# A change to a kernel

A Trainium2 kernel in raw Bass. Each change is traced through the code before it is run; then its result is given, and at the end why.

## The inputs

From the reference program:

~~~python
D_MODEL = 1024
BATCH = 1
SEQ = 256
DEPTH = 2
HEAD_DIM = 64
N_MOBA_HEADS = D_MODEL // (2 * HEAD_DIM)
N_DSA_HEADS = D_MODEL // (2 * HEAD_DIM)
MOBA_WIDTH = N_MOBA_HEADS * HEAD_DIM
DSA_WIDTH = N_DSA_HEADS * HEAD_DIM
MIX_WIDTH = MOBA_WIDTH + DSA_WIDTH
ROPE_THETA = 500000.0
ROPE_DIM = HEAD_DIM // 4
MOBA_BLOCK = 256
MOBA_TOPK = 3
MOBA_Q_CHUNK = 32
N_IDX_HEADS = 8
IDX_DIM = 64
DSA_TOPK = 256
DSA_Q_CHUNK = 64
D_FF = 2816
CONV_WIDTH = 3
NORM_EPS = 1e-6
N_MOD = 6
PROJ_WIDTH = 3 * MOBA_WIDTH + 3 * DSA_WIDTH + N_IDX_HEADS * IDX_DIM + IDX_DIM + N_IDX_HEADS
D_MIX = D_MODEL
S5_WIDTH = D_MIX // 2
S5_GROUP_CH = 16
S5_GROUPS = S5_WIDTH // S5_GROUP_CH
S5_STATE = 64
S5_CHUNK = 128
GLA_WIDTH = D_MIX - S5_WIDTH
GLA_HEADS = 4
GLA_DK = GLA_WIDTH // 2
GLA_HEAD_K = GLA_DK // GLA_HEADS
GLA_HEAD_V = GLA_WIDTH // GLA_HEADS
GLA_GATE_RANK = 16
GLA_GATE_TAU = 16.0
GLA_CHUNK = 64
IN_COLS = S5_WIDTH + 2 * GLA_DK + 2 * GLA_WIDTH + GLA_GATE_RANK
N_EXPERTS = 8
def setup_inputs(seed=0):
    out = dict(first_inputs(seed))
    for name, value in second_inputs(seed + 1).items():
        if name != "x":
            out[name + "_2"] = value
    return out
def setup_inputs(seed=0):
    import zlib
    import numpy as np
    out = dict(_drawn_inputs(seed))
    spreads = {}
    factors = {'g_post_mix': 3.225,
     'g_pre_ffn': 2.961,
     'b_conv': 3.409,
     'g_post_ffn': 4.053,
     'mod_b_2': 3.206,
     's5_lam_re_2': 64.0,
     's5_lam_im_2': 33.832,
     's5_log_dt_2': 35.912,
     's5_b_re_2': 35.408,
     's5_b_im_2': 54.616,
     's5_c_re_2': 43.696,
     's5_c_im_2': 38.544,
     's5_b_glu_2': 64.0,
     'gla_b_alpha_2': 8.0,
     'gla_head_gain_2': 5.808,
     'ln_mix_b_2': 2.721,
     'moe_b_router_2': 5.621,
     'ln_ffn_b_2': 2.839}
    for name, (base, spread) in spreads.items():
        noise = np.random.default_rng([zlib.crc32(name.encode()), seed]).standard_normal(out[name].shape)
        drawn = base * np.exp(spread * noise) if base else spread * noise
        out[name] = jnp.asarray(drawn.astype(out[name].dtype))
    for name, factor in factors.items():
        out[name] = (out[name] * factor).astype(out[name].dtype)
    return out
~~~

## The kernel

This version passes the check below. Parts that the changes do not touch are left out, as marked.

~~~python
import math
import numpy as np
import concourse.bass as bass
from concourse import mybir
F32 = mybir.dt.float32
F32R = mybir.dt.float32r
U8 = mybir.dt.uint8
ALU = mybir.AluOpType
ACT = mybir.ActivationFunctionType
AX = mybir.AxisListType
P = 128
D = 1024
S = 256
NT = S // P
KD = D // P
LAYERS = 4
NMOD = 6
HD = 64
NH = 8
ROPE = HD // 4
TOPK = S // 4
PROJ1 = 3 * NH * HD * 2 + 8 * 64 + 64 + 8
# ... lines 23 to 25 left out
CW = 256
ADA = NMOD * D // CW
AT = ADA - 1
ADA_MIX = 14
# ... lines 30 to 32 left out
REGION = 20224
SLOT = KD * CW
# ... lines 35 to 51 left out
GROUPS = FF[3] // MW
CAP = P
OVER = 32
# ... lines 55 to 63 left out
STEP = {what: j for j, what in enumerate(TURN)}
# ... lines 65 to 90 left out
    key = np.arange(S)
# ... lines 92 to 116 left out
        self.count, self.at, self.owner = {}, {}, {}
    def of(self, engine):
        return Done(self, engine)
    def until(self, *event):
        return self.sems[event[0]], self.known[event]
# ... lines 122 to 127 left out
        self.signals, self.engine, self.last = signals, engine, None
    def begin(self):
        self.before = dict(self.signals.count)
# ... lines 131 to 137 left out
        s.at[event] = s.count[name]
# ... lines 139 to 146 left out
        s.at[event] = s.count[name]
# ... lines 148 to 208 left out
def program(nc, A, out, sems, known):
    sig = Signals(sems, known)
    until, within = sig.until, sig.within
# ... lines 212 to 217 left out
    def split(ap):
        return bass.AP(parts[ap.tensor.name], ap.offset, ap.ap)
    def whole(ap):
        return split(ap).bitcast(F32)
    plan = chunk_plan()
    where = {key: i for i, (key, _) in enumerate(plan)}
    x = sb("x", NT * D).rearrange("p (t d) -> p t d", t=NT)
    xn = sb_split("xn", NT * D).rearrange("p (t d) -> p t d", t=NT)
    hT = sb_split("hT", KD * S).rearrange("p (k s) -> p k s", k=KD)
    ring = sb_split("ring", SLOTS * SLOT)
    mod_gate = sb("mod_gate", 3 * D).rearrange("p (m d) -> p m d", m=3)
# ... lines 229 to 235 left out
    rows = sb("rows", 2 * D).rearrange("p (m d) -> p m d", m=2)
    ffn_rows = sb_split("ffn_rows", 8 * S)
    hf = ffn_rows[:, 0:4 * S].rearrange("p (b s) -> p b s", b=4)
    ffn_tmp = ffn_rows[:, 4 * S:8 * S].rearrange("p (b s) -> p b s", b=4)
# ... lines 240 to 245 left out
    before = sb("before_sb", NE * NE).rearrange("p (a b) -> p a b", a=NE)
# ... lines 247 to 261 left out
    region = sb_split("region", REGION)
    class Carve:
        def __init__(self, at=0):
            self.at = at
        def __call__(self, pattern, **sizes):
            n = math.prod(sizes.values())
            v = region[:, self.at:self.at + n]
            self.at += n
            assert self.at <= REGION, self.at
# ... lines 271 to 278 stand in the diff
    idx_acc = c1("", t=NT, s=S)
    idx_work = c1("", t=NT, s=S)
    dsa_mask = c1("", t=NT, s=S)
    rope_t = c1("", v=4, t=NT, h=16, f=8)
    top8 = c1("", t=NT, n=8)
    w_idx = c1("", t=NT, n=8)
    att_nm = c1("", u=12, h=4)
# ... lines 286 to 294 stand in the diff
    eC = c2("", j=16, s=S)
    eS = c2("", j=16, s=S)
    uT = c2("", c=4, s=S)
    gqT = c2("", c=2, s=S)
    gkT = c2("", c=2, s=S)
    aT = c2("", s=S)
# ... lines 301 to 310 left out
    h_states = [(h5[:, 0, 0], h5[:, 0, 1]), (h5[:, 1, 0], h5[:, 1, 1]),
                (ffn_rows[:, 1024:1536].rearrange("p (j s) -> p j s", j=2), ffn_rows[:, 1536:2048].rearrange("p (j s) -> p j s", j=2)),
# ... lines 313 to 320 left out
    w_hi = [low("", n=SLOT), low("", n=SLOT), high("", n=SLOT), high("", n=SLOT)]
# ... lines 322 to 329 left out
    scT = ffn_rows[:, 0:1024].rearrange("p (b j c i) -> p b j c i", b=2, j=2, c=2)
# ... lines 331 to 335 left out
    earlier = cm("", n=P)
# ... lines 337 to 366 left out
    psum = [nc.alloc_psum_tensor(f"bank{i}", [P, 512], F32)[:, :] for i in range(8)]
    bank_of = {}
# ... lines 369 to 372 left out
    def loaded(key, r=None, back=0):
        i = where[key]
        n, each = 16 * (i // SLOTS + 1), 16 * CHUNKS // SLOTS
        return sems[f"slot_loaded{i % SLOTS}"], n if r is None else r * each + n - back * each
# ... lines 377 to 382 left out
    def col(l, name, n=1, at=0):
        r = (PROW if l < 2 else PROW2)[name] + at
        b = 2 * l + r // P if l < 2 else 4 + l - 2
        return pcol[:, b, r % P:r % P + n]
# ... lines 387 to 391 left out
    def source(key, turn=None):
# ... lines 393 to 420 left out
    def chunk(key):
        _, k, n = source(key)
        return slot(key)[:, 0:k * n].rearrange("p (k n) -> p k n", k=k)
# ... lines 424 to 428 left out
        key = ("in", l, n)
        return in_hi[(PROJ_ORDER.index(n) - IN_WHOLE) % len(in_hi)].rearrange("p (k n) -> p k n", k=KD), chunk(key)
    def moe_parts(e, j):
        key = ("moe", 3, e, j)
# ... lines 433 to 437 left out
        return ("pe_used", "out", l, 3) if stage == "mix" else ("pe_used", "down", l, 0, ffn_groups(l) - 1)
# ... lines 439 to 446 left out
    with nc.Block() as block:
        @block.tensor
        def _(pe):
# ... lines 450 to 472 left out
            def ada_sum(l, part, q, first):
                key = ("ada", l, q)
                pe.wait_ge(*loaded(key))
# ... lines 476 to 480 left out
                m.then_inc(*done("pe_used", *key))
# ... lines 482 to 518 left out
            def hT_ready(l, stage):
                pe.wait_ge(*until("hT", l, stage, 2))
                pe.wait_ge(*until("hTd", l, stage, 3))
            def first_projections(l):
# ... lines 523 to 532 left out
                def hT_half(t):
                    pe.wait_ge(*until("hT", l, "t", t, 2))
                    pe.wait_ge(*until("hTd", l, "t", t, 3))
                def half(i, t):
                    n, o = first[i]
                    key = ("in", l, n)
                    pe.wait_ge(*loaded(key))
# ... lines 540 to 553 left out
            def in_tokens(l, n, among=None):
                key = ("in", l, n)
                pe.wait_ge(*loaded(key))
# ... lines 557 to 564 left out
            def in_tokens_split(l, n):
# ... lines 566 to 569 left out
                pe.wait_ge(*until("w_lo", "in", l, n))
                wh, w = in_part(l, n)
                o = bank(key, ("in_out", l, n)).rearrange("p (t n) -> p t n", t=NT)
                for t in range(NT):
                    ts = slice(t * P, (t + 1) * P)
# ... lines 575 to 577 left out
            def in_features(l, n, among, parts=(0, 1)):
# ... lines 579 to 582 left out
                if parts[0] == 0:
                    pe.wait_ge(*loaded(key))
# ... lines 585 to 616 left out
            def attention(l):
# ... lines 618 to 621 left out
                for u in range(len(UNITS1) + 2):
# ... lines 623 to 656 left out
                    if u >= 2:
                        g, t, n = UNITS1[u - 2]
                        heads = unit_heads(t, n)
                        if n == 0:
# ... lines 661 to 664 left out
                            bank_of[("o", l, g, t)] = b
                            o[g, t] = psum[b]
                        pe.wait_ge(*until("att_pT", l, u - 2))
                        for i, h in enumerate(heads):
                            for kb in range(t + 1):
                                at = (i * (t + 1) + kb) * P
                                vc = 1536 * g + 1024 + h * HD
                                m = nc.tensor.matmul(o[g, t][:, h * HD:(h + 1) * HD], att_pT[:, (u - 2) % 2, at:at + P],
                                                     proj[:, kb, vc:vc + HD], start=kb == 0, stop=kb == t)
# ... lines 674 to 676 left out
                pe.wait_ge(*until("oT_out", l, 1))
# ... lines 678 to 682 left out
                pe.wait_ge(*until("oT_out", l, 3))
            def o_transposes(l, g, among):
                for t in range(NT):
                    pe.wait_ge(*until("att_on", l, g, t))
                for b in (2 * g, 2 * g + 1):
                    transposes(("oT", l, b), ("oT_out", l, b),
                               [(i * S + t * P, xn[:, t, (2 * b + i) * P:(2 * b + i + 1) * P])
                                for i in range(2) for t in range(NT)], among)
# ... lines 691 to 707 stand in the diff
                    m.then_inc(*done("pe_used", "y", l, "mix"))
            def out_second(l):
                for n in (2, 3):
                    out_tokens(l, n, 0)
                if l < 2:
                    for n in (2, 3):
                        out_tokens(l, n, 1)
                    return
                for c in range(2):
                    for n in (2, 3):
                        pe.wait_ge(*loaded(("out", l, n)))
                        for k in range(2):
                            m = nc.tensor.matmul(y_tiles[2 + c], hT[:, 2 * n + k, P:2 * P], chunk(("out", l, n))[:, k, c * 512:(c + 1) * 512],
                                                 start=False, stop=n + k == 4, skip_group_check=True)
                        if c:
                            m.then_inc(*done("pe_used", "out", l, n))
                    if c == 0:
                        m.then_inc(*done("pe_tile", "y", l, "mix"))
            def product(o, a_hi, a_lo, b_hi, b_lo, start, stop):
                nc.tensor.matmul(o, split(a_hi), split(b_hi), start=start, stop=False, skip_group_check=True)
                nc.tensor.matmul(o, split(a_lo), split(b_hi), start=False, stop=False, skip_group_check=True)
                return nc.tensor.matmul(o, split(a_hi), split(b_lo), start=False, stop=stop, skip_group_check=True)
            def ffn(l):
                tiles = [None] * 4
                up_banks = range(3)
                def up(g):
                    keys = [("up", l, 0, g, m) for m in (0, 1)]
                    for i in range(2):
                        o = bank(("up", l, 0, 2 * g + i), ("up_out", l, 0, 2 * g + i), up_banks)
                        for m, key in enumerate(keys):
                            if i == 0:
                                pe.wait_ge(*until("w_lo", *key))
                            w, wh = chunk(key), hi_part(key)
                            for k in range(KD):
                                sl = slice(i * P, (i + 1) * P)
                                if (g, m, i, k % 2) == (0, 0, 0, 0):
                                    pe.wait_ge(*until("hT_lo", l, k // 2))
                                last = product(o[:, m * S:(m + 1) * S], wh[:, k, sl], w[:, k, sl], hT_hi[:, k, :], hT[:, k, :],
# ... lines 746 to 748 left out
                            elif i == 1:
                                last.then_inc(*done("pe_used", "up", l, g))
                def down_part(f, t, cols=(0, 1)):
                    key = ("down", l, 0, f // 2)
                    w, wh = chunk(key), hi_part(key)
                    pe.wait_ge(*until("up_out", l, 0, f))
                    ts = slice(t * P, (t + 1) * P)
                    for c in cols:
                        cs = slice(c * 512, (c + 1) * 512)
# ... lines 758 to 760 left out
                def down(g):
# ... lines 762 to 766 left out
                    last.then_inc(*done("pe_used", "down", l, 0, g))
                def last_downs(gs):
                    for t, cols in ((0, (0, 1)), (1, (0,)), (1, (1,))) if l == 2 else ((0, (0, 1)), (1, (0, 1))):
                        for g in gs:
# ... lines 771 to 773 left out
                            if t and cols[-1]:
                                last.then_inc(*done("pe_used", "down", l, 0, g))
                            elif g == gs[-1]:
                                last.then_inc(*(done("pe_tile", "y", l, "ffn") if t else done("pe_used", "y", l, "ffn")))
# ... lines 778 to 799 left out
            def mixer_two(l):
# ... lines 801 to 805 left out
                norm_tiles(l, "mix", b_turned)
# ... lines 807 to 883 left out
                def glu(b):
                    key = ("glu", l)
                    pe.wait_ge(*loaded(key))
# ... lines 887 to 895 left out
                def late_tokens(t):
                    key = ("in", l, GLA_CHUNK)
                    pe.wait_ge(*loaded(key))
# ... lines 899 to 923 left out
                for n, half in enumerate(LEVELS):
# ... lines 925 to 927 left out
                    for t in range(NT):
                        for c in range(2):
                            for par in range(2):
                                r = 64 * par
                                at = c * S + t * P
                                kk = gK[r:r + 64, (n + 1) % 2, at:at + P] if half else gkT[r:r + 64, c, t * P:(t + 1) * P]
# ... lines 934 to 961 left out
            def route():
# ... lines 963 to 966 left out
                for b in range(4):
                    pe.wait_ge(*until("hTd" if b % 2 else "hT", 3, "ffn", b))
# ... lines 969 to 986 left out
            def mixture():
# ... lines 988 to 1005 left out
                def over_products(j, n, late=False):
# ... lines 1007 to 1009 left out
                    if not late:
                        pe.wait_ge(*loaded(("moe", 3, "wide", j), n, 1))
                    if what == "down":
                        if a == 0:
                            pe.wait_ge(*until("act_chain", "over_hT", g))
# ... lines 1015 to 1044 left out
                def body(e, r):
                    now, before_ = turn_waits(e, r)
                    wide = e == "wide"
                    for j, (what, g, a) in enumerate(TURN):
# ... lines 1049 to 1061 left out
                        if what == "down":
                            for i in range(2):
                                hs = slice((2 * a + i) * P, (2 * a + i + 1) * P)
                                for c in range(2):
                                    cs = slice(c * 512, (c + 1) * 512)
# ... lines 1067 to 1093 left out
                        if j + wide in Z_AT and before_:
                            i = Z_AT[j + wide]
                            if i == 0:
                                pe.wait_ge(*until("dve_chain", "over_x"))
                                pe.wait_ge(*until("act_chain", "over_spread"))
# ... lines 1099 to 1160 left out
            norm_tiles(0, "mix")
# ... lines 1162 to 1203 left out
        def _(sp):
# ... lines 1205 to 1208 left out
            for i, (key, _) in enumerate(plan[:body]):
# ... lines 1210 to 1212 left out
                sp.dma_start(chunk(key), src).then_inc(sems[f"slot_loaded{i % SLOTS}"], 16)
            sp.wait_ge(*until("turns"))
            n = sp.value_load(turns[0:1, 0:1], min_val=NE - 2, max_val=TURNS - 2)
            with sp.Fori(0, n) as r:
                turn = sp.value_load(turns[0:1, bass.ds(r + 1, 1)], min_val=0, max_val=NE - 1)
                for c in range(CHUNKS):
# ... lines 1219 to 1222 left out
                    sp.dma_start(chunk(key), src).then_inc(sems[f"slot_loaded{(body + c) % SLOTS}"], 16)
            turn = sp.value_load(turns[0:1, TURNS - 1:TURNS], min_val=0, max_val=NE - 1)
            for c in range(CHUNKS):
# ... lines 1226 to 1228 left out
                sp.dma_start(chunk(key), src).then_inc(sems[f"slot_loaded{(body + c) % SLOTS}"], 16)
# ... lines 1230 to 1235 left out
        def _(pool):
# ... lines 1237 to 1243 left out
            def table_step(l, k, h0):
# ... lines 1245 to 1256 left out
                nc.gpsimd.tensor_tensor(oc, oc, ta, ALU.subtract).then_inc(*done("pool_chain", l, k, h0, 4))
# ... lines 1258 to 1278 left out
            def mixture():
                def body(e, r):
                    now, _ = turn_waits(e, r)
                    for j in range(CHUNKS):
                        if by_pool(j):
# ... lines 1284 to 1287 left out
                            nc.gpsimd.tensor_tensor(split(w), w, whole(hi), ALU.subtract).then_inc(*done("moe_lo_pool", j, e))
# ... lines 1289 to 1296 left out
            def rotate(l, u):
# ... lines 1298 to 1310 left out
                nc.gpsimd.tensor_tensor(h[0], h[0], p5[:, 0], ALU.subtract).then_inc(*done("pool_chain", l, "r", u, 4))
# ... lines 1312 to 1337 left out
            for l in range(LAYERS):
# ... lines 1339 to 1343 left out
                else:
                    pool.wait_ge(*until("pe_used", "down", l - 1, 0, ffn_groups(l - 1) - 1))
# ... lines 1346 to 1365 left out
        def _(act):
# ... lines 1367 to 1370 left out
            def run(out_, in_, func, *event, **kw):
                return nc.scalar.activation(out_, in_, func, **kw).then_inc(*done(*event))
# ... lines 1373 to 1381 left out
            def norm_out(l, stage):
                act.wait_ge(*until("scales", l, stage))
                scale, shift = modulation(l, stage)
                for b in (0, 2):
                    p_ = tile("norm", l, stage, b)
                    for i in range(2):
                        k = 2 * b + i
                        name = ("hT", l, stage, b) if i else ("hT_half", l, stage, b)
                        run(hT[:, k, :], p_[:, i * S:(i + 1) * S], ACT.Identity, *name,
                            scale=scale[:, k:k + 1], bias=shift[:, k:k + 1])
            def norm_halves(l):
                act.wait_ge(*until("scales", l, "mix"))
                scale, shift = modulation(l, "mix")
                for t in range(NT):
                    for b in (0, 2):
                        act.wait_ge(*until("pe_tile", "norm_t", l, t, b))
                        p_ = psum[bank_of["norm", l, "mix", b]]
                        for i in range(2):
                            k = 2 * b + i
                            name = ("hT", l, "t", t, b) if i else ("hT_half", l, "mix", t, b)
                            run(hT[:, k, t * P:(t + 1) * P], p_[:, i * S + t * P:i * S + t * P + P], ACT.Identity, *name,
                                scale=scale[:, k:k + 1], bias=shift[:, k:k + 1])
            def norm_split(l):
                act.wait_ge(*until("scales", l, "ffn"))
                scale, shift = modulation(l, "ffn")
                def high_part(b):
                    run(split(hT_hi[:, 2 * b:2 * b + 2, :]), hT[:, 2 * b:2 * b + 2, :], ACT.Copy, "hT_hi", l, b)
                for b in (0, 2):
                    p_ = tile("norm", l, "ffn", b)
                    for i in range(2):
                        k = 2 * b + i
                        run(hT[:, k, :], p_[:, i * S:(i + 1) * S], ACT.Identity, "hT_half", l, "ffn", b, i,
                            scale=scale[:, k:k + 1], bias=shift[:, k:k + 1])
# ... lines 1415 to 1440 left out
            def in_leading(l, i):
                n = PROJ_ORDER[i]
                act.wait_ge(*loaded(("in", l, n)))
# ... lines 1444 to 1446 left out
                run(split(hi), w, ACT.Copy, "w_hi", "in", l, n)
# ... lines 1448 to 1453 left out
            def mixer_one(l):
# ... lines 1455 to 1463 left out
                act.wait_ge(*(until("hT", 1, "t", 1, 2) if l else until("hT", 0, "mix", 2)))
                for b in range(4):
                    run(split(hT_hi[:, 2 * b:2 * b + 2, :]), hT[:, 2 * b:2 * b + 2, :], ACT.Copy, "hT_hi", l, "in", b)
                for i, n in enumerate(PROJ_ORDER):
# ... lines 1468 to 1470 left out
                    if i == 4:
                        for j in range(2):
                            p_ = tile("qk", l, 0, "qi", j)
                            run(qk[:, 0, 2 * j:2 * j + 2, :].rearrange("p c s -> p (c s)"), p_, ACT.Copy, "qk_out", l, "qi", j)
                        p_ = tile("kiT", l)
                        run(kiT, p_[:, 0:S], ACT.Copy, "kiT_out", l)
                    if 6 <= i < 9:
                        for t, n2 in IDX_PAIRS[i - 6]:
# ... lines 1479 to 1482 left out
                            run(idx_r[:, order % 2, :], p_, ACT.Relu, "idx_relu", l, t, n2, scale=0.125)
                for b, name in ((1, "mq"), (2, "mk")):
                    for j in range(2):
                        p_ = tile("qk", l, b, name, j)
                        run(qk[:, b, 2 * j:2 * j + 2, :].rearrange("p c s -> p (c s)"), p_, ACT.Copy, "qk_out", l, name, j,
                            scale=0.125 if b == 1 else 1.0)
                def o_squares(g, t):
                    act.wait_ge(*until("att_o", l, g, t))
                    act.wait_ge(*done.prev())
                    run(junk[:, 0:512], xn[:, t, g * 512:(g + 1) * 512], ACT.Square, "o_ssq", l, g, t,
                        accum_out=stat[:, 16 + 2 * g + t:17 + 2 * g + t])
                def o_turned(bs):
                    for b in bs:
# ... lines 1496 to 1503 stand in the diff
                            for j in range(2):
                                p_ = tile("qk", l, b, name, j)
                                run(qk[:, b, 2 * j:2 * j + 2, :].rearrange("p c s -> p (c s)"), p_, ACT.Copy, "qk_out", l, name, j,
                                    scale=0.125 if b == 0 else 1.0)
                    act.wait_ge(*until("att_max", l, u))
                    if u >= 2:
                        act.wait_ge(*until("pe_tile", "pT", l, u - 2))
                    kn = (t + 1) * P
                    heads = unit_heads(t, n)
                    for i, h in enumerate(heads):
                        event = ("att_exp", l, u) if i == len(heads) - 1 else ("act_chain", l, "exp", u, i)
                        run(att_p[:, u % 2, i * kn:(i + 1) * kn], att_s[:, u % 2, i * kn:(i + 1) * kn], ACT.Exp, *event,
# ... lines 1516 to 1523 stand in the diff
                    p_ = tile("BT", l, r)
                    run(Bst[:, r].rearrange("p c n -> p (c n)"), p_, ACT.Copy, "bst", l, r)
                norm_out(l, "mix")
                feats = {8: aT[0:16, :], 0: uT[:, 0:2, :], 1: uT[:, 2:4, :], 2: gqT, 3: gkT}
                def features_out(n):
                    p_ = tile("in", l, n)
                    dst = feats[n] if n == 8 else feats[n].rearrange("p c s -> p (c s)")
                    run(dst, p_[0:16, 0:S] if n == 8 else p_, ACT.Copy, "in_out", l, n, scale=0.125 if n == 2 else 1.0)
# ... lines 1532 to 1534 left out
                run(gz[:, 1], gz[:, 1], ACT.Exp, "act_chain", l, "lse")
# ... lines 1536 to 1538 left out
                def token_out(n):
                    p_ = tile("in", l, n).rearrange("p (t n) -> p t n", t=NT)
                    run(vg[:, :, (n - 4) * CW:(n - 3) * CW], p_, ACT.Copy if n < 6 else ACT.Silu, "in_out", l, n)
# ... lines 1542 to 1545 left out
                def blocks(n):
                    h = LEVELS[n]
                    for par in range(2):
                        p_ = tile("lv", l, n, par).rearrange("p (a i) -> p a i", a=4)
                        o = scT[:, par].rearrange("p j c i -> p (j c) i")
                        for r in range(0, P, 2 * h):
                            last = r + 2 * h == P
                            run(o[r:r + h, :, r + h:r + 2 * h], p_[r:r + h, :, r + h:r + 2 * h], ACT.Copy,
                                *(("gla_blocks", l, n, par) if last else ("act_chain", l, "block", n, par, r)))
# ... lines 1555 to 1560 left out
                for m, half in enumerate([P] + LEVELS[:-1]):
                    act.wait_ge(*until("gla_d", l, half))
                    run(gD[:, m % 2, :], gD[:, m % 2, :], ACT.Exp, "gla_e", l, half, scale=1.0 / 16)
                    if m == 1:
                        gelu(1)
                        for par in range(2):
                            p_ = tile("off", l, par)
                            run(scO[:, par].rearrange("p c i -> p (c i)"), p_[:, 0:S], ACT.Copy, "gla_blocks", l, "off", par)
# ... lines 1569 to 1605 left out
            def mixture():
                def leading_part(e, r, j):
                    key = ("moe", 3, e, j)
                    now, before_ = turn_waits(e, r)
                    act.wait_ge(*loaded(key, r, int(e == "wide")))
# ... lines 1611 to 1616 left out
                def picked(e, r):
                    for b in range(2):
                        act.wait_ge(*(until("moe_picked", b, e) if r is None else within(r, 0, "moe_picked", b, e)))
                        for i in range(4):
                            k = 4 * b + i
                            run(xg[:, k, :], psum[2 + b][:, i * CAP:(i + 1) * CAP], ACT.Identity, "moe_xg", k, e,
                                scale=scale_col[:, 1, k:k + 1], bias=mod_col[:, 1, 24 + k:25 + k])
# ... lines 1624 to 1688 left out
            def leading(key):
                chunks = ffn_chunks(key[1])
                i = chunks.index(key)
                act.wait_ge(*loaded(key))
                if i >= len(w_hi):
                    act.wait_ge(*until(*chunk_used(chunks[i - len(w_hi)])))
# ... lines 1695 to 1713 left out
            def ffn(l):
                groups = ffn_groups(l)
                for g in range(groups):
# ... lines 1717 to 1721 left out
                    for f in (2 * g, 2 * g + 1):
                        p_ = tile("up", l, 0, f)
                        if l < 2:
                            if g:
                                act.wait_ge(*until("up_act", l, 0, f - 2))
                            run(ffn_tmp[:, f % 2, :], p_[:, 0:S], ACT.Identity, "tap", l, f,
                                scale=col(l, "w_conv", 1, 44 + f), bias=col(l, "b_conv", 1, f))
# ... lines 1729 to 1777 left out
            run(stat[:, 61:62], x[:, 0, 0:1], ACT.Copy, "param_rows")
            for b in range(2):
                p_ = tile("param", b)
                n = 512 if b == 0 else 256
                run(pcol[:, 4 * b:4 * b + n // P, :].rearrange("p n c -> p (n c)"), p_[:, 0:n], ACT.Copy, "pcol", b)
            for l in range(LAYERS):
                if l < 2:
# ... lines 1785 to 1790 stand in the diff
                    post_squares(l, "mix", 0)
                    post_squares(l, "mix", 1)
                    squares(l, "ffn", (0,))
                if l < 3:
                    leading(("up", l, 0, 0, 1))
# ... lines 1796 to 1801 left out
                if l == 3:
# ... lines 1803 to 1805 left out
                    for g in range(2):
                        run(router_out[32 * g:32 * g + NE, :], p_[32 * g:32 * g + NE, 0:S], ACT.Copy, "router_out", g)
# ... lines 1808 to 1818 left out
        def _(dve):
            done = sig_dve
            v = nc.vector
            def tile(*key):
                dve.wait_ge(*until("pe_tile", *key))
                return psum[bank_of[key]]
# ... lines 1825 to 1827 left out
            def link():
                chain[0] += 1
                return done("dve_chain", chain[0])
            def acc_out(l, part, last):
                dve.wait_ge(*until("pe_used", "ada", l, last))
                o = psum[bank_of["ada", l, part]][:, 0:CW]
                if part == "rest":
                    v.tensor_tensor(mod_acc, o, mod_acc, ALU.add).then_inc(*done("mod_acc", l, part))
                else:
                    v.tensor_copy(mod_acc, o).then_inc(*done("mod_acc", l, part))
            def columns_out(l, part, q0, q1):
                p_ = tile("columns", l, part)[:, 0:2 * ADA].rearrange("p (i q) -> p q i", i=2)
                bias = col(l, "b_ada" if l < 2 else "mod_b_2", 2 * (q1 - q0), 2 * q0).rearrange("p (q i) -> p q i", i=2)
# ... lines 1841 to 1854 left out
            def rstd(dst, src, scale, eps, *key):
                v.tensor_scalar(dst, src, scale, eps, ALU.mult, ALU.add).then_inc(*done("variance", *key))
                dve.wait_ge(*until("rstd", *key))
            def variance(dst, src, scale, eps, *key):
                v.tensor_scalar(dst, src, scale, eps, ALU.mult, ALU.add).then_inc(*done("variance", *key))
            def scales(l, stage):
# ... lines 1861 to 1864 left out
                if l < 2:
                    v.scalar_tensor_tensor(dst, s, 1.0, col(l, "g_pre_" + stage, 8), ALU.add, ALU.mult).then_inc(*done("scales", l, stage))
# ... lines 1867 to 1876 left out
            def rest(key):
                dve.wait_ge(*until("w_hi", *key))
                v.tensor_tensor(split(chunk(key)), chunk(key), whole(hi_part(key)), ALU.subtract).then_inc(*done("w_lo", *key))
# ... lines 1880 to 1886 left out
            def norm(l, stage):
                scale, shift = modulation(l, stage)
# ... lines 1889 to 1894 left out
            def norm_halves(l):
                scale, shift = modulation(l, "mix")
# ... lines 1897 to 1907 left out
            def norm_split(l):
                scale, shift = modulation(l, "ffn")
                def low_part(b):
                    dve.wait_ge(*until("hT_hi", l, b))
                    h = hT[:, 2 * b:2 * b + 2, :]
                    v.tensor_tensor(split(h), h, whole(hT_hi[:, 2 * b:2 * b + 2, :]), ALU.subtract).then_inc(*done("hT_lo", l, b))
# ... lines 1914 to 1921 left out
            def rope(l, c0, heads, *event):
                a = proj[:, :, c0:c0 + heads * HD].rearrange("p t (h d) -> p t h d", d=HD)
                x1, x2 = a[:, :, :, 0:8], a[:, :, :, 8:16]
                for t in range(NT):
# ... lines 1926 to 1934 left out
                    v.tensor_tensor(y1, ta, tb, ALU.subtract).then_inc(*link())
                    v.tensor_tensor(y2, tc, td, ALU.add).then_inc(*(done(*event) if t else link()))
            def in_low(l, n):
                dve.wait_ge(*until("w_hi", "in", l, n))
                hi, w = in_part(l, n)
                v.tensor_tensor(split(w), w, whole(hi), ALU.subtract).then_inc(*done("w_lo", "in", l, n))
# ... lines 1941 to 1973 left out
            def attention(l):
                n_units = len(UNITS1)
                def spread(g, t):
                    i = 2 * g + t
                    dve.wait_ge(*until("o_ssq", l, g, t))
                    variance(stat[:, 36 + i:37 + i], stat[:, 16 + i:17 + i], 1.0 / 512, 1e-6, l, "o", g, t)
                def finish(g, t):
                    i = 2 * g + t
# ... lines 1982 to 1987 stand in the diff
                        kn, nh = (t + 1) * P, 2 if t else 4
                        p_ = tile("sc", l, u)
                        if u >= 2:
                            dve.wait_ge(*until("att_exp", l, u - 2))
                        s = att_s[:, u % 2, :].rearrange("p (h k) -> p h k", h=nh)
                        mask = (dsa_mask if g else causal)[:, t, 0:kn].unsqueeze(1).broadcast_to([P, nh, kn])
# ... lines 1994 to 2010 left out
                    if u >= 2:
                        g, t, n = UNITS1[u - 2]
                        if n == (3 if t else 1):
                            dve.wait_ge(*until("pe_tile", "pv", l, u - 2))
                            v.reciprocal(att_ri[:, g, t, :], att_rs[:, g, t, :]).then_inc(*link())
                            after()
                            o = psum[bank_of["o", l, g, t]].rearrange("p (h d) -> p h d", d=HD)
                            v.tensor_tensor(xn[:, t, g * 512:(g + 1) * 512].rearrange("p (h d) -> p h d", d=HD), o,
                                            att_ri[:, g, t, :].unsqueeze(2).broadcast_to([P, NH, HD]), ALU.mult)\
                                .then_inc(*done("att_o", l, g, t))
                    if u in (6, 10, 12):
# ... lines 2022 to 2030 stand in the diff
                after()
                v.tensor_tensor(gate, gate, rows[:, 0, :], ALU.mult).then_inc(*link())
            def post_root(l, stage):
                gate = mod_gate[:, 0 if stage == "mix" else 1 + l % 2, :]
                nl, nstage = (l, "ffn") if stage == "mix" else (l + 1, "mix")
                def gated(t, c):
                    sl = slice(c * 512, (c + 1) * 512)
# ... lines 2038 to 2041 left out
                    v.tensor_tensor(xn[:, t, sl], psum[bank_of["y", l, stage, 2 * t + c]], gate[:, sl], ALU.mult)\
                        .then_inc(*(done("y_gated", l, stage, t, 1) if c else link()))
                def squared(t):
                    v.tensor_scalar(stat[:, 40 + t:41 + t], stat[:, 8 + 2 * t:9 + 2 * t], 1.0 / D, 1e-6, ALU.mult, ALU.add).then_inc(*link())
                    dve.wait_ge(*until("y_ssq", l, stage, 2 * t + 1))
                    after()
                    v.scalar_tensor_tensor(stat[:, 42 + t:43 + t], stat[:, 9 + 2 * t:10 + 2 * t], 1.0 / D, stat[:, 40 + t:41 + t],
# ... lines 2049 to 2070 left out
            def post_layer(l, stage):
                gate = mod_gate[:, 0 if stage == "mix" else 1 + l % 2, :]
                columns = ((56, 57, 58), (12, 13, 14))
                def gated(t, c):
                    i, sl = 2 * t + c, slice(c * 512, (c + 1) * 512)
                    dve.wait_ge(*until(*(("pe_tile", "y", l, stage) if (t, c) == (1, 0) else y_ready(l, stage, t))))
                    v.scalar_tensor_tensor(xn[:, t, sl], gate[:, sl], 1.0, psum[bank_of["y", l, stage, i]], ALU.add, ALU.mult)\
# ... lines 2078 to 2108 left out
            def last_norm(n):
# ... lines 2110 to 2125 left out
                for t, (mu, var, rs) in enumerate(columns):
                    v.scalar_tensor_tensor(xn[:, t, :], x[:, t, :], stat[:, mu:mu + 1], rows[:, 0, :], ALU.subtract, ALU.mult).then_inc(*link())
# ... lines 2128 to 2133 left out
            def mixture():
# ... lines 2135 to 2179 left out
                def other_places():
                    rest_ = wide[:, 1:NE - 1].unsqueeze(1).broadcast_to([P, NT, NE - 2])
                    for what, to in ((rank_of, place), (cb, weight)):
                        last_ = what[:, :, NE - 1:NE].broadcast_to([P, NT, NE - 2])
                        after()
                        v.tensor_tensor(mine[:, :, 1:NE - 1], last_, what[:, :, 1:NE - 1], ALU.subtract).then_inc(*link())
# ... lines 2186 to 2244 left out
                def y_low(now, e):
                    for c in range(2):
                        cs = slice(c * 512, (c + 1) * 512)
                        dve.wait_ge(*now("moe_y", c))
                        v.tensor_tensor(split(moe_y_lo[:, cs]), psum[6 + c], whole(moe_y[:, cs]), ALU.subtract).then_inc(*done("moe_y_lo", c, e))
                def x_part(e, r):
                    for b in range(2):
                        ks = slice(4 * b, 4 * b + 4)
                        dve.wait_ge(*(until("moe_xg_hi", b, e) if r is None else within(r, 0, "moe_xg_hi", b, e)))
                        v.tensor_tensor(split(xg[:, ks, :]), xg[:, ks, :], whole(xg_hi[:, ks, :]), ALU.subtract).then_inc(*done("moe_xg_lo", b, e))
                def low_part(j, e, now):
                    dve.wait_ge(*now("moe_hi", j))
                    hi, w = moe_parts(e, j)
                    v.tensor_tensor(split(w), w, whole(hi), ALU.subtract).then_inc(*done("moe_lo", j, e))
                def over_x_parts():
# ... lines 2260 to 2262 left out
                    scale = scale_col[:, 1, :].unsqueeze(2).broadcast_to([P, KD, OVER])
                    shift = mod_col[:, 1, 24:24 + KD].unsqueeze(2).broadcast_to([P, KD, OVER])
                    v.tensor_tensor(over_x, p_, scale, ALU.mult).then_inc(*link())
                    after()
                    v.tensor_tensor(over_x, over_x, shift, ALU.add).then_inc(*done("dve_chain", "over_x"))
                def over_product(g):
                    dve.wait_ge(*until("pe_tile", "over", STEP["up", g, 1]))
                    dve.wait_ge(*until("act_chain", "over_silu", g))
                    if g:
                        dve.wait_ge(*until("pe_tile", "over_turned", g - 1))
                    v.tensor_tensor(over_h, psum[2 + g % 2][:, P:2 * P], over_s, ALU.mult).then_inc(*done("dve_chain", "over_h", g))
                def body(e, r):
                    now, before_ = turn_waits(e, r)
                    wide_ = e == "wide"
                    product = {STEP["up", g, 1] + 2: g for g in range(GROUPS)}
# ... lines 2278 to 2349 left out
                for c, cs in enumerate(halves):
                    v.tensor_tensor(y_gated[:, cs], psum[6 + c], gate[:, cs], ALU.mult).then_inc(*done("post", 3, "ffn", "y", c))
                for c, cs in enumerate(halves):
                    dve.wait_ge(*until("moe_y_last", c))
                    v.tensor_tensor(split(moe_y_lo[:, cs]), y_gated[:, cs], whole(moe_y[:, cs]), ALU.subtract).then_inc(*done("moe_y_lo", c, "last"))
                dve.wait_ge(*until("pe_tile", "over_done"))
                for c, cs in enumerate(halves):
                    r = slice(64 * c, 64 * c + 64)
                    v.tensor_tensor(over_gated[r, :], psum[5][r, :], gate[r, cs], ALU.mult).then_inc(*done("post", 3, "ffn", "over_y", c))
                dve.wait_ge(*until("act_chain", "over_y"))
                v.tensor_tensor(split(over_y_lo), over_gated, whole(over_y), ALU.subtract).then_inc(*done("dve_chain", "over_y_lo"))
                last_norm(n)
            def ffn(l):
                def low_down(g):
                    key = ("down", l, 0, g)
                    dve.wait_ge(*until("w_hi", *key))
                    v.tensor_tensor(split(chunk(key)), chunk(key), whole(hi_part(key)), ALU.subtract).then_inc(*done("w_lo_down", l, g))
                groups = ffn_groups(l)
                for g in range(groups):
# ... lines 2369 to 2373 left out
                    for f in (2 * g, 2 * g + 1):
# ... lines 2375 to 2388 left out
                        v.tensor_copy(split(hf_hi[f % 4]), hf[:, f % 4, :]).then_inc(*link())
                        after()
                        v.tensor_tensor(split(hf[:, f % 4, :]), hf[:, f % 4, :], whole(hf_hi[f % 4]), ALU.subtract).then_inc(*done("up_out", l, 0, f))
# ... lines 2392 to 2409 left out
            def s5_params(l, half):
# ... lines 2411 to 2413 left out
                def ts(o, i, a, b, f, g=None):
# ... lines 2415 to 2477 left out
            def s5(l):
# ... lines 2479 to 2482 left out
                def c_parts():
# ... lines 2484 to 2490 left out
                    v.tensor_tensor(o0, o0, tmp, ALU.subtract).then_inc(*link())
# ... lines 2492 to 2495 left out
                    v.scalar_tensor_tensor(o1, o1, -1.0, tmp, ALU.mult, ALU.subtract).then_inc(*done("cst", l))
# ... lines 2497 to 2503 left out
                def gate_sums():
# ... lines 2505 to 2507 left out
                    v.scalar_tensor_tensor(z, gb.rearrange("p c s -> p (c s)"), 0.0, gz[:, 1].rearrange("p c s -> p (c s)"), ALU.min, ALU.subtract).then_inc(*link())
# ... lines 2509 to 2522 left out
                for u in range(8):
# ... lines 2524 to 2533 left out
                    v.tensor_tensor(re, w5[:, 1], re, ALU.subtract).then_inc(*link())
# ... lines 2535 to 2544 left out
                    if u in DVE_UNITS:
# ... lines 2546 to 2553 left out
                        v.tensor_tensor(h[0], h[0], im, ALU.subtract).then_inc(*link())
# ... lines 2555 to 2563 left out
            def gla(l, y_sum):
# ... lines 2565 to 2569 left out
                def factors(m):
# ... lines 2571 to 2574 left out
                    v.tensor_tensor(d[:, :, 0:h], mid, b[:, :, 0:h], ALU.subtract).then_inc(*link())
                    v.tensor_tensor(d[:, :, h:2 * h], b[:, :, h:2 * h], mid, ALU.subtract).then_inc(*done("gla_d", l, h))
# ... lines 2577 to 2622 left out
            def route():
# ... lines 2624 to 2633 left out
                v.tensor_tensor(sh, lg, m1[:, :, 0:1].broadcast_to([P, NT, NE]), ALU.subtract).then_inc(*done("moe_shift"))
# ... lines 2635 to 2674 left out
            for l in range(LAYERS):
# ... lines 2676 to 2681 left out
                if l < 2:
                    for i, n in enumerate(PROJ_ORDER):
                        if i == IN_WHOLE - 1:
                            dve.wait_ge(*until("pe_tile", "in", l, n))
                            for b in range(4):
                                dve.wait_ge(*until("hT_hi", l, "in", b))
                                h = hT[:, 2 * b:2 * b + 2, :]
                                v.tensor_tensor(split(h), h, whole(hT_hi[:, 2 * b:2 * b + 2, :]), ALU.subtract).then_inc(*done("hT_lo", l, "in", b))
                        if IN_WHOLE <= i + 2 < len(PROJ_ORDER):
                            in_low(l, PROJ_ORDER[i + 2])
                        if i == 2:
# ... lines 2693 to 2696 left out
                            v.tensor_scalar(w_idx, proj[:, :, WI:WI + 8], float(np.float32(8 ** -0.5)), None, ALU.mult).then_inc(*link())
# ... lines 2698 to 2775 left out
~~~

## The check

Each version is built for the chip and then run in the instruction-level simulator with its race detector on. The run must end, and the outputs must be finite and agree with the reference within bounds. A version can fail by a data race, a semaphore race, a deadlock, NaN or inf, wrong values, a read of memory that it has not written, or a refusal by the build. The simulator fills memory that was never written with NaN and refuses most reads of bytes that still belong to an earlier tile. The race detector takes semaphore waits and drains, with what follows from them, as order. Queue order serves between TensorE's matmuls and transposes, except in the row-tile case below; on another engine it does not order a compute instruction's write after an earlier compute instruction's read, whatever the distance. It also counts as data races, when nothing orders them, two engines on one PSUM bank and 32-partition quadrant, reads included; two matmuls from different row tiles of one tiling mode into one bank and quadrant; and two Pool instructions in which different Q7 cores both read or both write the same 16 partitions, the cores being counted from each operand's start partition. A wait on an engine's compute instruction covers its earlier compute instructions. Most reads of SBUF or PSUM bytes last written under another tensor's name are refused, padding included.

## Change 1, to the kernel above

~~~diff
--- before.py
+++ after.py
@@ -271,8 +271,11 @@
             names = " ".join(sizes)
             return v.rearrange(f"p ({names}) -> p {names}", **dict(list(sizes.items())[:-1])) if len(sizes) > 1 else v
     c1 = Carve()
-    proj = c1("", t=NT, n=PROJ1)
+    proj = c1("", t=NT, n=PROJ1 + 24)
+    c1("", n=16)
+    qk_at = c1.at
     qk = c1("", b=4, c=4, s=S)
+    idx_at = c1.at
     kiT = c1("", s=S)
     kidup = c1("", t=NT, n=P)
     idx_r = c1("", b=2, s=512)
@@ -286,9 +289,12 @@
     att_rs = c1("", g=2, t=NT, h=NH)
     att_ri = c1("", g=2, t=NT, h=NH)
     in_at = c1.at
+    rows_of = lambda at: region[:, at:at + SLOT].rearrange("p (k n) -> p k n", k=2)
+    out_hi = [rows_of(idx_at), rows_of(qk_at + 4 * S), proj[:, :, 0:D], proj[:, :, 1536:1536 + D]]
     att_s = c1("", b=2, s=512)
     att_p = c1("", b=2, s=512)
     att_pT = c1("", b=2, s=512)
+    oT_hi = [(att_s.rearrange("p b s -> p (b s)") if k >= KD // 2 else ffn_rows)[:, k % (KD // 2) * S:(k % (KD // 2) + 1) * S] for k in range(KD)]
     ci = Carve(in_at)
     in_hi = [ci("", n=SLOT), ci("", n=SLOT), ffn_rows]
     c2 = Carve()
@@ -691,17 +697,21 @@
             y_tiles = [None] * 4
             def out_tokens(l, n, t):
                 key = ("out", l, n)
-                pe.wait_ge(*loaded(key))
+                pe.wait_ge(*(until("w_lo", *key) if l < 2 else loaded(key)))
                 if n == 0:
                     for c in range(2):
                         i = 2 * t + c
                         y_tiles[i] = bank(("y", l, "mix", i), y_free(l, "mix", i), ((4, 6, 5, 7)[i],))
-                w = chunk(key)
+                w, ts = chunk(key), slice(t * P, (t + 1) * P)
                 for k in range(2):
                     kk = 2 * n + k
                     for c in range(2):
-                        m = nc.tensor.matmul(y_tiles[2 * t + c], hT[:, kk, t * P:(t + 1) * P], w[:, k, c * 512:(c + 1) * 512],
-                                             start=kk == 0, stop=kk == KD - 1, skip_group_check=True)
+                        cs = slice(c * 512, (c + 1) * 512)
+                        if l < 2:
+                            m = product(y_tiles[2 * t + c], oT_hi[kk][:, ts], hT[:, kk, ts], out_hi[n][:, k, cs], w[:, k, cs], kk == 0, kk == KD - 1)
+                        else:
+                            m = nc.tensor.matmul(y_tiles[2 * t + c], hT[:, kk, ts], w[:, k, cs],
+                                                 start=kk == 0, stop=kk == KD - 1, skip_group_check=True)
                 if t:
                     m.then_inc(*done("pe_used", *key))
                 elif n == 3:
@@ -1496,8 +1506,10 @@
                         p_ = tile("oT", l, b)
                         for i in range(2):
                             k = 2 * b + i
-                            name = ("oT_out", l, b) if i else ("act_chain", l, "oT", b)
-                            run(hT[:, k, :], p_[:, i * S:(i + 1) * S], ACT.Copy, *name, scale=col(l, "g_moba_out", 1, k))
+                            run(split(oT_hi[k]), p_[:, i * S:(i + 1) * S], ACT.Copy, "act_chain", l, "oT", k, scale=col(l, "g_moba_out", 1, k))
+                def out_leading(n):
+                    act.wait_ge(*loaded(("out", l, n)))
+                    run(split(out_hi[n]), chunk(("out", l, n)), ACT.Copy, "w_hi", "out", l, n)
                 for u, (g, t, n) in enumerate(UNITS1):
                     if g == 1 and (t, n) == (0, 0):
                         for b, name in ((0, "dq"), (3, "dk")):
@@ -1516,8 +1528,12 @@
                             bias=att_nm[:, u, i:i + 1], accum_out=att_rs[:, g, t, h:h + 1])
                     if u in (4, 8, 10):
                         o_squares(*{4: (0, 0), 8: (0, 1), 10: (1, 0)}[u])
+                out_leading(0)
                 o_turned((0, 1))
+                out_leading(1)
                 o_squares(1, 1)
+                out_leading(2)
+                out_leading(3)
                 o_turned((2, 3))
             def mixer_two(l):
                 for r in range(2):
@@ -1785,6 +1801,8 @@
                     mixer_one(l)
                 else:
                     mixer_two(l)
+                if l < 2:
+                    act.wait_ge(*until("pe_used", "out", l, 1))
                 if l < 3:
                     leading(("up", l, 0, 0, 0))
                 if l < 2:
@@ -1982,6 +2000,17 @@
                     dve.wait_ge(*until("rstd", l, "o", g, t))
                     o = xn[:, t, g * 512:(g + 1) * 512]
                     v.tensor_scalar(o, o, stat[:, 36 + i:37 + i], None, ALU.mult).then_inc(*done("att_on", l, g, t))
+                def out_low(n):
+                    dve.wait_ge(*until("w_hi", "out", l, n))
+                    w = chunk(("out", l, n))
+                    v.tensor_tensor(split(w), w, whole(out_hi[n]), ALU.subtract).then_inc(*done("w_lo", "out", l, n))
+                def o_low(b):
+                    p_ = psum[bank_of["oT", l, b]]
+                    for i in range(2):
+                        k = 2 * b + i
+                        dve.wait_ge(*until("act_chain", l, "oT", k))
+                        v.scalar_tensor_tensor(split(hT[:, k, :]), p_[:, i * S:(i + 1) * S], col(l, "g_moba_out", 1, k), whole(oT_hi[k]),
+                                               ALU.mult, ALU.subtract).then_inc(*(done("oT_out", l, b) if i else link()))
                 for u in range(n_units + 2):
                     if u < n_units:
                         g, t, n = UNITS1[u]
@@ -2022,9 +2051,18 @@
                         spread(*{6: (0, 0), 10: (0, 1), 12: (1, 0)}[u])
                     if u in (7, 11, 13):
                         finish(*{7: (0, 0), 11: (0, 1), 13: (1, 0)}[u])
-                acc_out(l + 1, "mix", ADA_MIX - 1)
+                    if u == 12:
+                        out_low(0)
+                o_low(0)
+                o_low(1)
                 spread(1, 1)
                 finish(1, 1)
+                out_low(1)
+                acc_out(l + 1, "mix", ADA_MIX - 1)
+                out_low(2)
+                out_low(3)
+                o_low(2)
+                o_low(3)
             def post_gain(l, stage):
                 gate = mod_gate[:, 0 if stage == "mix" else 1 + l % 2, :]
                 dve.wait_ge(*until(f"rows_{stage}{l}", 0))
~~~

### Trace

1. Hunks in order.
- H1: `proj` rows grow from `PROJ1` to `PROJ1 + 24`, 16 pad words follow, and `qk_at`, `idx_at` record offsets in `region`.
- H2: `out_hi[0..3]` alias `region` at `idx_at`, at `qk_at + 4*S`, `proj[:, :, 0:D]` and `proj[:, :, 1536:1536+D]`. `oT_hi[k]` aliases `ffn_rows` (k<4) and `att_s` (k>=4).
- H3: PE `out_tokens` for l<2 waits on `w_lo` and runs `product` on `oT_hi`, `hT`, `out_hi`, `w`.
- H4: ACT `o_turned` writes `split(oT_hi[k])` with event `act_chain oT k`; new `out_leading` signals `w_hi out`.
- H5: calls `out_leading(0..3)` around `o_turned` and `o_squares(1,1)`.
- H6: ACT waits on `pe_used out l 1` before `leading(up,0,0,0)`.
- H7: DVE `out_low` (chunk minus `out_hi`) and `o_low` (reads PSUM bank `oT`, writes `hT`, signals `oT_out`).
- H8: DVE call order; `acc_out` moves later.

2. Offsets in words. PROJ1 = 3072+512+64+8 = 3656, now 3680 per row, and `proj` = 7360. `qk_at` = 7376, `qk` = 4096, `idx_at` = 11472. Then kiT 256, kidup 256, idx_r 1024, idx_acc 512, idx_work 512, dsa_mask 512, rope_t 1024, top8 16, w_idx 16, att_nm 48, att_rs 32, att_ri 32 give `in_at` = 15712. The `att_*` tiles end at 18784. `ci` takes 2×2048 and ends at 19808 <= 20224, so the `Carve` assert holds.

3. Aliases.
- `out_hi[0]` = 11472..13520: kiT, kidup, idx_r, idx_acc. `dsa_mask` starts at 14032 and is outside it.
- `out_hi[1]` = 8400..10448: `qk` blocks b=1,2 (mq, mk).
- `out_hi[2]` covers columns 0..1023 of `proj`; V for g=0 is at `vc` 1024..1535.
- `out_hi[3]` covers columns 1536..2559; V for g=1 is at 2560..3071. Neither V range is overwritten.
- Shapes are [P,2,1024], which matches `chunk(out)` as used with `k in range(2)` and 2×512 columns.

4. Do the ACT overwrites of the `out_hi` bytes follow their earlier readers? `out_leading(0)` comes after the last unit's `act.wait_ge(until("att_max", l, u))`, a DVE event that covers DVE's earlier index work. That DVE step waited on `tile("sc", l, u)`, which covers earlier PE reads of kiT and of mq/mk in the g=0 score matmuls. The `proj` q/k columns are read by the transposes that ACT awaited through `tile("qk", ...)`, and by DVE `rope` before those. ACT's own writes of idx_r, kiT and qk precede DVE or PE consumers that ACT later waits on. These four close through the `att_max` and `qk` waits.

5. `oT_hi[4..7]` in `att_s`: ACT's exps read `att_s`, and ACT later writes it in `o_turned((2,3))`. That follows `tile("oT", l, 2)`, where PE has waited `att_pT` and `att_on(1,t)` downstream of the last exp, so the write after read is ordered. `oT_hi[0..3]` in `ffn_rows` 0..1023: this was `in_hi[2]`, read by PE in the input projections and by DVE `in_low`, and both precede the events ACT has awaited. It is written as `split(...)`, a float32r name, before PE reads it, and PE waits on `oT_out`, which follows the `act_chain` events.

6. The new two-engine use of the `oT` bank. `o_transposes` puts `i*S + t*P` for i,t in 0..1 into one bank per b, so columns 0..255 hold k=2b and columns 256..511 hold k=2b+1, on all 128 partitions. ACT issues two reads with no wait between them:
- `run(split(oT_hi[k]), p_[:, i*S:(i+1)*S], ...)` for i=0 increments `act_chain oT 0`.
- The same call for i=1 increments `act_chain oT 1`.

7. DVE `o_low(0)`, i=0: `dve.wait_ge(until("act_chain", l, "oT", 0))`, then `scalar_tensor_tensor` reads `p_[:, 0:256]` of that bank. Is ACT's i=1 read of `p_[:, 256:512]` ordered against it? The wait is on the first ACT instruction only, and it covers earlier ACT instructions, not the next one. The earlier DVE waits are checked in turn: `out_low(0)` at u=12 waits on `w_hi out 0`, which ACT signals before `o_turned((0,1))`. `finish(1,0)` waits on `rstd` for (1,0), whose producer is not printed; it is fed by `spread(1,0)`, and `att_on(1,0)` is not shown to depend on ACT's k=1 copy. `att_o` waits on PE `pv`, and no printed PE wait before it names an `oT` ACT event. In the other direction, ACT does not wait on DVE between its two copies. So no printed line orders the two reads.

8. The Trainium skill, PSUM page, states that a ScalarE read and a VectorE read of one bank and quadrant collide even at disjoint columns, and the check counts unordered reads by two engines on one bank and quadrant as a race. The pair is ACT k=1 against DVE k=0.

9. The other banks. For b=1, DVE k=2 waits on ACT k=2 only, and ACT k=3 is unordered. `o_low(2)` follows `out_low(3)`, which waits on `w_hi out 3`; ACT signals that before `o_turned((2,3))`, so ACT k=5 against DVE k=4 is open. For b=3, ACT k=7 against DVE k=6 is open as well. For i=1, the wait on k=2b+1 covers both ACT reads, and those instructions are clean. Even if an unprinted `rstd` wait happened to cover b=0, the b=2 and b=3 pairs have only printed waits between `out_low(3)` and their reads.

10. Deadlock question, which matters because it could come first. ACT order: leading(0), oT 0,1, leading(1), squares(1,1), leading(2), leading(3), oT 2,3. DVE `o_low(0..1)` needs PE's `oT` 0,1, which need `att_on(0,t)` from u=7 and u=11. `o_squares(1,1)` needs `att_o(1,1)` from DVE u=13, which is before `o_low`. `out_leading(3)` needs chunk out 3 loaded before `oT` 2,3, so its ring slot must be free without `pe_used out` of a later step. `SLOTS` and the plan are left out, so this is not settled. A stall there would come after the b=0 race in layer 0. The wait in H6 on `pe_used out l 1` needs `oT_out` 0,1 and `w_lo` 0,1, and whatever PE's omitted order runs before it.

11. Build legality. `scalar_tensor_tensor` has one PSUM tensor input, an SBUF pointer scalar and an SBUF second input, all starting at partition 0, which is allowed. `split` on `proj` slices keeps offset and pattern. `out_low` in place has the form hi/lo with both inputs from partition 0. `bank_of["oT", l, b]` is set while PE is traced, and PE's block is printed before DVE's. `start=kk == 0` goes only on the first of the three products, into separate banks 4, 6, 5, 7, so accumulation is intact.

12. Weighing. The bank conflict between DVE `o_low` at i=0 and ACT's second `o_turned` copy is unordered on every schedule, and it is first met in layer 0 at bank `oT` 0. The slot question of step 10 is only possible and comes later. The forecast is a data race on a PSUM bank.

Verdict before the run: it fails with a data race (chance of passing: 7 in 100).

### Result

The version failed with a data race.

~~~text
PsumBankConflict: PSUM bank conflict (core 0): DVE READ(bank4) and the earlier Activation READ(bank4) both use PSUM bank 4, partitions 0-31, and nothing orders them: the earlier instruction is Activation instruction #143 and engine DVE is only synchronized with Activation instructions through #142.
Prior Instruction I-13765 : ACT Activation out=[dt.float32r@ffn_rows_part_52_set+256:[[2048, 128], [1, 256]]] in=[dt.float32@bank4_set+256:[[512, 128], [1, 256]], 0, dt.float32@pcol_set+57:[[768, 128], [1, 1]], 0] func=ActivationFunctionType.Copy  update:S[act_chain]++1
Current Instruction I-16263 : DVE TensorScalarPtr wait:S[act_chain]>=21 out=[dt.float32r@hT_part_50_set:[[2048, 128], [1, 256]]] in=[dt.float32@bank4_set:[[512, 128], [1, 256]], dt.float32@pcol_set+56:[[768, 128], [1, 1]], dt.float32@ffn_rows_part_52_set:[[2048, 128], [1, 256]]] op0=AluOpType.mult reverse0=False op1=AluOpType.subtract reverse1=False apply_transpose=False is_tensor_scalar_addr=False is_scalar_tensor_tensor=True is_tensor_tensor_scan=False negate_second_output=False  update:S[dve_chain]++1
~~~

## Trying a fix

Steps 6 to 9 found this: `o_low(0)` at i=0 waits `act_chain>=21`, which reaches Activation #142 only. #143, the k=1 copy (`bank4` +256, `pcol` +57), stays unordered against the DVE read of `bank4`. The repair must wait on copy `2 * b + 1` for every b.

~~~diff
--- before.py
+++ after.py
@@ -2009,5 +2009,5 @@
                     for i in range(2):
                         k = 2 * b + i
-                        dve.wait_ge(*until("act_chain", l, "oT", k))
+                        dve.wait_ge(*until("act_chain", l, "oT", 2 * b + 1))
                         v.scalar_tensor_tensor(split(hT[:, k, :]), p_[:, i * S:(i + 1) * S], col(l, "g_moba_out", 1, k), whole(oT_hi[k]),
                                                ALU.mult, ALU.subtract).then_inc(*(done("oT_out", l, b) if i else link()))
~~~

Both DVE reads of a bank now follow both ACT copies out of it, for all four b, and `oT_out` still follows every reader. ACT waits on nothing of DVE between its two copies, so the later wait closes no cycle. No event or count changes. What remains is a fault that the first one hid: the ring slots of the `out` chunks, or an alias of `out_hi` or `oT_hi` with a reader in a left-out line. Chance of passing: 73 in 100.

The patched version passed the check.

The run confirms that waiting on copy `2 * b + 1` closes the race; the patched version was not run on a chip. This cures the fault: VectorE gives up only the overlap of its first read with ScalarE's second copy of the same bank, which was the fault itself. The split arithmetic of the change stays whole. The same line serves all four b, and the printed lines show no other place to mend. The left-out ring slots and aliases raised no message.

## Why change 1 failed

The rule is in the check and in the Trainium skill, "PSUM — Partial Sum Buffer": two engines must not access one bank and quadrant together, reads and disjoint columns included. Before the change ScalarE alone copied the `oT` results out of these banks, so those results had no second reader. A chip would be harmed when the two reads overlap (not run): that page reports `PSUM_COLLISION`, status 1004, and wrong data for colliding readers.

The trace in hindsight. Steps 6 to 9 decided it, and their pair for b=0 is the one reported. Step 7 left the producer of `rstd` open; the message shows that it does not cover the second copy. The offsets of steps 2 and 3 recount correctly (7376, 11472, 15712, 19808). Step 4 leaned on left-out readers of `proj` and the index tiles, and no race showed there. Step 10 left the ring slots open; the patched version changes only the wait in `o_low` and passed, so no slot stall arises in the simulator. The pairs of step 9 for b=1 to 3 were not reported separately; the same changed wait orders them.

To carry over. When a change makes a second engine access a PSUM bank and quadrant that another engine also reads or writes, check that waits order it against every one of the other engine's accesses there, whichever engine goes first, and not only against the access to the columns it needs.
